# A change to a kernel

A Trainium2 kernel in raw Bass. Each change is traced through the code before it is run; then its result is given, and at the end why.

## The inputs

From the reference program:

~~~python
D_MODEL = 1024
BATCH = 1
SEQ = 256
DEPTH = 1
FOX_HEADS = 8
FOX_HEAD_DIM = 64
FOX_WIDTH = FOX_HEADS * FOX_HEAD_DIM
RET_HEADS = 4
RET_HEAD_DIM = 128
RET_WIDTH = RET_HEADS * RET_HEAD_DIM
MIX_WIDTH = FOX_WIDTH + RET_WIDTH
D_FF = 4 * D_MODEL
Q_BLOCK = 128
RET_CHUNK = 128
ROPE_BASE = 10000.0
EPS = 1e-6
N_MOD = 6
IN_COLS = 4 * FOX_WIDTH + FOX_HEADS + 4 * RET_WIDTH
DEPTH_2 = 2
NSA_HEADS = 8
NSA_KV_GROUPS = 2
NSA_HPG = NSA_HEADS // NSA_KV_GROUPS
NSA_HEAD_DIM = 64
NSA_WIDTH = NSA_HEADS * NSA_HEAD_DIM
NSA_KV_WIDTH = NSA_KV_GROUPS * NSA_HEAD_DIM
NSA_N_KV = 6
CMP_BLOCK = 32
CMP_STRIDE = 16
SEL_BLOCK = 64
SEL_TOP_N = 16
WINDOW = 512
NSA_QBLOCK = 64
POOL_WINDOWS = (2, 4, 8, 16)
POOL_GROUPS = len(POOL_WINDOWS)
POOL_WIDTH = D_MODEL - NSA_WIDTH
POOL_GROUP_DIM = POOL_WIDTH // POOL_GROUPS
A_IN = NSA_WIDTH + NSA_N_KV * NSA_KV_WIDTH + 3 * NSA_HEADS + POOL_WIDTH
GLA_HEADS = 4
GLA_KEY_WIDTH = D_MODEL // 2
GLA_VAL_WIDTH = D_MODEL
GLA_GATE_RANK = 16
def setup_inputs(seed=0):
    out = dict(first_inputs(seed))
    for name, value in second_inputs(seed + 1).items():
        if name != "x":
            out[name + "_2"] = value
    return out
def setup_inputs(seed=0):
    import zlib
    import numpy as np
    out = dict(_drawn_inputs(seed))
    spreads = {}
    factors = {'q_norm_gain': 8.0,
     'k_norm_gain': 8.0,
     'fox_out_gain': 8.0,
     'ret_out_gain': 7.239,
     'a_cmp_pos_2': 7.672,
     'a_cmp_b1_2': 54.69,
     'c_gate_b_2': 5.543}
    for name, (base, spread) in spreads.items():
        noise = np.random.default_rng([zlib.crc32(name.encode()), seed]).standard_normal(out[name].shape)
        drawn = base * np.exp(spread * noise) if base else spread * noise
        out[name] = __import__('jax').numpy.asarray(drawn.astype(out[name].dtype))
    for name, factor in factors.items():
        out[name] = (out[name] * factor).astype(out[name].dtype)
    return out
~~~

## The kernel

This version passes the check below. Parts that the changes do not touch are left out, as marked.

~~~python
from contextlib import ExitStack
import concourse.bass as bass
from concourse import mybir
F32 = mybir.dt.float32
F32R = mybir.dt.float32r
BF16 = mybir.dt.bfloat16
ACT = mybir.ActivationFunctionType
ALU = mybir.AluOpType
AX = mybir.AxisListType.X
P = 128
D = 1024
S = 256
NT = S // P
KC = D // P
FF = 4 * D
# ... lines 16 to 19 left out
TW = 1024
RAW = 6
SPL = 6
LEAD = 3
BLK = 4
KPT = 2
FFB = 256
MLP_STEPS = FF // FFB
MLP_TILES = 4 * MLP_STEPS
# ... lines 29 to 36 left out
T_OUT = T_IN + BLK * len(W_IN)
T_MLP0 = T_OUT + 2 * BLK
T_AIN = T_MLP0 + MLP_TILES
T_AOUT = T_AIN + BLK * len(A_IN)
T_MLP1 = T_AOUT + 2 * BLK
T_CIN = T_MLP1 + MLP_TILES
T_COUT = T_CIN + BLK * len(C_IN)
T_MLP2 = T_COUT + 2 * BLK
# ... lines 45 to 47 left out
ADA_FIRST = 2 * KC
ADA_PE = (4, 6, 15)
ADA_AFTER = [8, 9, 10] + list(range(12, 21)) + list(range(24, 36))
def raw_plan():
    seq = [("ada", n) for n in range(KC)] + [("w", s) for s in range(4)] + [("ada", n) for n in range(KC, ADA_FIRST)]
# ... lines 53 to 59 left out
    assert n == 6 * KC
    return seq
RAW_SEQ = raw_plan()
W_AT = [r for r, (kind, n) in enumerate(RAW_SEQ) if kind == "w"]
ADA_AT = [r for r, (kind, n) in enumerate(RAW_SEQ) if kind == "ada"]
# ... lines 65 to 79 left out
def constants():
# ... lines 81 to 110 left out
    for g, w in enumerate((2, 4, 8, 16)):
# ... lines 112 to 121 left out
def block_program(nc, dram, out):
    with ExitStack() as ctx:
# ... lines 124 to 128 left out
        whi = sb("whi", [P, SPL, TW], F32R)
        wlo = sb("wlo", [P, SPL, TW], F32R)
        x = sb("x", [P, NT, D])
        hT_hi = sb("hT_hi", [P, KC, S], F32R)
        hT_lo = sb("hT_lo", [P, KC, S], F32R)
# ... lines 134 to 138 left out
        uhi = sb("uhi", [P, 2, 512], F32R)
        ulo = sb("ulo", [P, 2, 512], F32R)
        sc = sb("sc", [P, 2, 512])
        pr = sb("pr", [P, 2, 512])
# ... lines 143 to 147 left out
        wsm = sb("wsm", [P, KC, 16])
        wsm_hi = sb("wsm_hi", [P, KC, 16], F32R)
        wsm_lo = sb("wsm_lo", [P, KC, 16], F32R)
        cvec = sb("cvec", [P, 4, KC])
# ... lines 152 to 172 left out
        AT = ctx.enter_context(nc.psum_tensor("AT", [P, 4, 512], F32))
# ... lines 174 to 177 left out
        w_used = sem("w_used")
# ... lines 179 to 204 left out
        relu_done, uhi_done, ulo_done, usq, up_mm, up_tr = [sem(n) for n in (
            "relu_done", "uhi_done", "ulo_done", "usq", "up_mm", "up_tr")]
# ... lines 207 to 219 left out
        def bank(pb, t):
            return PJ[:, 2 * (pb % 2) + t, :]
        B_IN, B_OUT = 0, 8
        B_MLP0, B_AIN = 10, 12
        B_AOUT, B_MLP1, B_CIN = 16, 18, 20
        B_COUT, B_MLP2 = 26, 28
        PROD = {B_OUT: 0, B_MLP0: 1, B_AOUT: 2, B_MLP1: 3, B_COUT: 4, B_MLP2: 5}
        FQ, FK, FV, OG, RV, RG = 0, 512, 1024, 1536, 2048, 2560
        RQ, RK = RG, FK
        VCB, PCT, CSB = 1816, 2328, 2584
        RT_, GVR = 1816, 2840
        N_U = 1304
        N_GT = 1280
        KB, POOLW = 4096, 5056
        LOGA, ST, GB, NG, GW2 = 0, 1024, 4096, 4608, 4864
        S_N1, S_FQ, S_FK, S_FO, S_RO, S_N2, S_LN, S_GO = 0, 2, 18, 34, 50, 58, 62, 70
        GRP = [(0, [0, 1, 2, 3]), (0, [4, 5, 6, 7]), (1, [0, 1]), (1, [2, 3]), (1, [4, 5]), (1, [6, 7])]
        GROUPS = [(br, t, heads) for br in (0, 0, 1) for t, heads in GRP]
        NF = len(GRP)
        S_BANK = [0, 1, 0, 1, 0, 1] + [1] * 12
        NSA_O = (3, 0)
# ... lines 241 to 246 stand in the diff
            if n == 1:
                return AT[:, 2 + t, :]
            return AT[:, 2 * t + j, :]
        u4 = lambda a: a[:, :, :].rearrange("p a (b s) -> p (a b) s", b=2)
        def split_dst(n, j):
            if n in (1, 7) and j == 0:
                return u4(uhi), u4(ulo)
            return hT_hi[:, 4 * j:4 * j + 4, :], hT_lo[:, 4 * j:4 * j + 4, :]
        def in_hT(n, j):
            return not (n in (1, 7) and j == 0)
        T_LAST = {1: T_OUT, 7: T_COUT}
        GLA_E = [(sc[:, 0, :], sc[:, 1, :], pr[:, 0, :]), (prT[:, 0, :], prT[:, 1, :], pr[:, 1, :])]
        raw_slot = lambda r: raw[:, r % RAW, :]
        block = ctx.enter_context(nc.Block())
        @block.sync
        def _(sp):
            def fetch(r, src, view=None):
                if r >= RAW:
                    sp.wait_ge(raw_done, r - RAW + 1)
                dst = raw_slot(r)
# ... lines 267 to 273 left out
            def fetch_ada(r):
                n = RAW_SEQ[r][1]
                rows = slice(n % KC * P, (n % KC + 1) * P)
                if n < ADA_FIRST:
                    fetch(r, dram["w_ada"][0, rows, 0:2 * D].rearrange("p (a b c) -> p a b c", a=2, b=2)[:, :, n // KC, :],
                          lambda d: d.rearrange("p (a c) -> p a c", a=2))
                else:
                    col = ADA_ORDER[n // KC] * D
                    fetch(r, dram["w_ada"][0, rows, col:col + D])
            def proj_tile(w, row, col, n=512):
                src = w[row:row + KPT * P, col:col + n].rearrange("(k p) n -> p k n", p=P)
                return src, lambda d: d.rearrange("p (k n) -> p k n", k=KPT)[:, :, 0:n]
            def fetch_block(w, s0, col, n=512):
                for i in range(BLK):
                    fetch_w(s0 + i, *proj_tile(w, i * KPT * P, col, n))
            def fetch_out(w, s0, row0):
                q = 0
                for half in range(2):
                    for h in range(2):
                        for i in range(2):
                            fetch_w(s0 + q, *proj_tile(w, (row0 + 512 * half) % D + i * KPT * P, 512 * h))
                            q += 1
            w1_view = lambda d: d.rearrange("p (k n) -> p k n", k=4)
            def fetch_mlp(w1, w2, s0):
                at = lambda v, n: bass.ds(v, n) if not isinstance(v, int) else slice(v, v + n)
                def up(j, half):
                    src = w1[half * 512:(half + 1) * 512, at(j * FFB, FFB)]
                    return src.rearrange("(k p) n -> p k n", p=P), w1_view
                def down(j, f):
                    return w2[at(j * FFB + f * P, P), :], None
                def steps(m):
                    return [down(m + 1, 0), down(m + 1, 1), up(m + 3, 0), up(m + 3, 1)]
                for k, f in enumerate([up(0, 0), up(0, 1), up(1, 0), up(1, 1), down(0, 0), down(0, 1), up(2, 0), up(2, 1)]):
                    fetch_w(s0 + k, *f)
                with sp.Fori(0, TURNS) as i:
                    for q in range(TURN):
                        for k, (src, view) in enumerate(steps(i * TURN + q)):
# ... lines 311 to 314 left out
                for k, f in enumerate([down(13, 0), down(13, 1), up(15, 0), up(15, 1),
                                       down(14, 0), down(14, 1), down(15, 0), down(15, 1)]):
                    fetch_w(s0 + MLP_TILES - 8 + k, *f)
            for r in range(KC):
                fetch_ada(r)
            for q, (b, i) in enumerate(FIRST):
                fetch_w(T_IN + q, *proj_tile(dram["w_in"][0], i * KPT * P, W_IN[b]))
            for b, col in list(enumerate(W_IN))[2:]:
                fetch_block(dram["w_in"][0], T_IN + BLK * b, col)
            fetch_out(dram["w_out"][0], T_OUT, 0)
            fetch_mlp(dram["w_mlp_in"][0], dram["w_mlp_out"][0], T_MLP0)
            for b, (col, n) in enumerate(A_IN):
                fetch_block(dram["a_w_in_2"][0], T_AIN + BLK * b, col, n)
            fetch_out(dram["a_w_out_2"][0], T_AOUT, 512)
            fetch_mlp(dram["mlp_w1_2"][0], dram["mlp_w2_2"][0], T_MLP1)
            for b, col in enumerate(C_IN):
                fetch_block(dram["c_w_in_2"][0], T_CIN + BLK * b, col)
            fetch_out(dram["c_w_out_2"][0], T_COUT, 0)
            fetch_mlp(dram["mlp_w1_2"][1], dram["mlp_w2_2"][1], T_MLP2)
            for t in range(NT):
                for j in range(2):
                    sp.wait_ge(src_ready, units(9) + 2 * t + j + 1)
                    sp.dma_start(out[0, rows_of(t), 512 * j:512 * (j + 1)],
# ... lines 338 to 411 left out
        def _(act):
# ... lines 413 to 418 left out
            def hi_to(s1):
                while nxt[0] <= s1:
# ... lines 421 to 423 left out
                    if s >= SPL:
                        act.wait_ge(w_used, s - SPL + 1)
                    nc.scalar.activation(whi[:, s % SPL, :], raw_slot(r), ACT.Copy).then_inc(hi_done, 1)
                    nxt[0] += 1
            def tiles(s0, s1, after, first=()):
                for s in range(s0, s1):
                    if s - s0 not in first:
# ... lines 431 to 434 left out
            def quarter_hi(n, q):
                t, j = QUARTERS[n][q]
                act.wait_ge(tr_done, units(n) + q + 1)
                if n in T_LAST and in_hT(n, j):
                    act.wait_ge(w_used, T_LAST[n])
                nc.scalar.activation(split_dst(n, j)[0][:, :, rows_of(t)],
# ... lines 441 to 454 left out
                for e in es:
                    ins = nc.scalar.activation(e, e, ACT.Exp, scale=-1.0)
                link(ins)
                for e in es:
                    nc.scalar.activation(e, e, ACT.Ln, bias=1.0).then_inc(gt_ln, 1)
            def gate_sig(k, e):
                act.wait_ge(gt_min, k + 1)
                nc.scalar.activation(e, e, ACT.Exp).then_inc(gt_sig, 1)
            def mlp(m, s0):
                j0 = m * MLP_STEPS
                def hi(k, i):
                    s, r = s0 + k, raw_of(s0 + k)
                    act.wait_ge(raw_full[r % RAW], i * (4 * TURN // RAW * 16) + 16 * (r // RAW + 1))
                    act.wait_ge(w_used, i * (4 * TURN) + (s - SPL + 1))
                    nc.scalar.activation(whi[:, s % SPL, :], raw_slot(r), ACT.Copy).then_inc(hi_done, 1)
                def relu(j, i=None):
                    n = j0 + j
                    at = lambda v, d: v if i is None else i * d + v
                    used = s0 + (2 + 2 * j if j < 2 else 4 * j)
                    act.wait_ge(w_used, at(used, 4 * TURN))
# ... lines 475 to 481 stand in the diff
                for t in range(NT):
                    if t == 0:
                        act.wait_ge(up_mm, m + 1)
                        if m:
# ... lines 486 to 492 stand in the diff
                hi_to(s0 + 7)
                relu(1)
                with act.Fori(0, TURNS) as i:
                    for q in range(TURN):
                        for k in range(4):
                            hi(8 + 4 * q + k, i)
                        relu(2 + q, i)
                nxt[0] = s0 + MLP_TILES - 8
                hi_to(s0 + MLP_TILES - 5)
                relu(MLP_STEPS - 2)
                hi_to(s0 + MLP_TILES - 1)
                relu(MLP_STEPS - 1)
            act.dma_start(cvec[:, 0, :], dram["c"].rearrange("a (k p) -> p (a k)", p=P),
                          allow_slow_non_contiguous=True).then_inc(ld_c, 16)
            act.dma_start(bada, dram["b_ada"][:, 0:2 * D]).then_inc(ld_bada, 16)
            act.dma_start(cst[:, 0:C_MIX], dram["const_c"][:, 0:C_MIX]).then_inc(ld_cst, 16)
            for t in range(NT):
                act.dma_start(x[:, t, :], dram["x"][0, rows_of(t), :]).then_inc(ld_x, 16)
            act.wait_ge(ld_c, 16)
            nc.scalar.activation(cvec[:, 1, :], cvec[:, 0, :], ACT.Exp, scale=-1.0).then_inc(exp_c, 1)
# ... lines 513 to 557 left out
            def head_squares(b):
                act.wait_ge(w_used, T_IN + (6, 8)[b])
                for t in range(NT):
                    if b > 0:
                        act.wait_ge(sc_free, 2 * (b - 1) + t + 1)
                    nc.scalar.activation(sc[:, t, :], bank(b, t), ACT.Square).then_inc(sq_done, 1)
# ... lines 564 to 569 left out
            def heads_out(f):
# ... lines 571 to 576 left out
                nc.scalar.activation(dst[:, 4 * j:4 * j + 4, rows_of(t)],
                                     AT[0:64, 2 + f % 2, :].rearrange("d (h s) -> d h s", h=4), ACT.Copy,
                                     scale=gain).then_inc(hd_done, 1)
            def block_out(pb, s_end, col, n=512, scale=1.0):
                act.wait_ge(w_used, s_end)
                for t in range(NT):
                    nc.scalar.activation(proj[:, t, col:col + n], bank(pb, t)[:, 0:n], ACT.Copy, scale=scale)\
                        .then_inc(bank_free[pb % 2], 1)
            def exps(n):
# ... lines 586 to 590 left out
                for u, h in enumerate(heads):
                    ins = nc.scalar.activation(pr[:, n % 2, u * w:(u + 1) * w], AT[:, S_BANK[n], u * w:(u + 1) * w],
# ... lines 593 to 599 left out
            def turned_out(f):
                t = f % 2
                act.wait_ge(rt_tr, f + 1)
                nc.scalar.activation(rows[:, f // 2, :].rearrange("d (h s) -> d h s", h=4)[:, :, rows_of(t)],
# ... lines 604 to 612 left out
            def gates_ln(b, col):
                act.wait_ge(w_used, T_IN + BLK * (b + 1))
                gate_ln([bank(b, t) for t in range(NT)], [proj[:, t, col:col + 512] for t in range(NT)])
# ... lines 616 to 664 left out
            def q_out(f):
                t, j = (f - 3) // 2, (f - 3) % 2
                nt_out(f, qT[0:64, :].rearrange("d (h s) -> d h s", h=8)[:, 4 * j:4 * j + 4, rows_of(t)])
# ... lines 668 to 687 left out
            def u_out():
                act.wait_ge(w_used, T_AIN + 16)
                for t in range(NT):
                    nc.scalar.activation(proj[:, t, N_U:N_U + 512], bank(B_AIN + 3, t), ACT.Copy).then_inc(bank_free[1], 1)
# ... lines 692 to 696 left out
            def pooled_hi():
                for g in range(4):
                    act.wait_ge(py_mm, g // 2 + 1)
                    nc.scalar.activation(u4(uhi)[:, g, :], PJ[:, 2 + g // 2, (g % 2) * S:(g % 2 + 1) * S], ACT.Copy,
                                         scale=pscale[:, g:g + 1]).then_inc(pl_hi, 1)
            def nsa_hi(t):
                act.wait_ge(at_pv, PV_DONE[1][t])
                act.wait_ge(cv_mm, 1)
                act.wait_ge(w_used, T_AOUT)
                nc.scalar.activation(hT_hi[:, 0:4, rows_of(t)], AT[:, NSA_O[t], :].rearrange("p (c s) -> p c s", c=4),
# ... lines 707 to 741 left out
            def gla_ln():
                for t in range(NT):
                    act.wait_ge(z_abs, t + 1)
                    ins = nc.scalar.activation(pr[:, t, :], prT[:, t, :], ACT.Exp, scale=-1.0)
                link(ins)
                for t in range(NT):
                    nc.scalar.activation(prT[:, t, :], pr[:, t, :], ACT.Ln, bias=1.0).then_inc(z_ln, 1)
# ... lines 749 to 758 left out
            def g_out(f):
                act.wait_ge(g_tr, f + 1)
                nc.scalar.activation((qT, kT)[f % 2][:, 0:D].rearrange("d (h s) -> d h s", h=4)[:, :, rows_of(f // 2)],
                                     AT[:, (1, 2, 3, 1)[f], :].rearrange("d (h s) -> d h s", h=4),
                                     ACT.Copy).then_inc(g_trd, 1)
            def gla_squares(t):
                act.wait_ge(go_mm, t + 1)
                for h in range(4):
                    c = slice(256 * (h % 2), 256 * (h % 2 + 1))
                    ins = nc.scalar.activation((sc, pr)[t][:, h // 2, c], AT[:, 2 * t + h // 2, c], ACT.Square,
# ... lines 769 to 771 left out
            def r_ln(j):
                act.wait_ge(w_used, T_CIN + 20 + 4 * j)
                gate_ln([bank(B_CIN + 4 + j, t) for t in range(NT)], [r_at(j, t) for t in range(NT)])
# ... lines 775 to 797 left out
        def _(dve):
# ... lines 799 to 809 left out
            def raw_to(end):
                while nxt[0] < end:
                    r = nxt[0]
                    kind, n = RAW_SEQ[r]
                    if kind == "w":
                        dve.wait_ge(hi_done, n + 1)
                        tt(wlo[:, n % SPL, :], raw_slot(r), whi[:, n % SPL, :].bitcast(F32),
                           ALU.subtract).then_inc(raw_done, 1)
                    else:
# ... lines 819 to 827 left out
                        if n < ADA_FIRST:
                            sums = acc[:, 0:2 * D].rearrange("p (a b c) -> p a b c", a=2, b=2)[:, :, n // KC, :]
                            tile = raw_slot(r).rearrange("p (a c) -> p a c", a=2)
                        else:
                            sums, tile = acc[:, ADA_ORDER[n // KC] * D:(ADA_ORDER[n // KC] + 1) * D], raw_slot(r)
                        c = cvec[:, 3, n % KC:n % KC + 1]
                        if n % KC == 0 and n < ADA_FIRST:
# ... lines 835 to 838 left out
            def tiles(s0, s1, after, first=()):
                for s in range(s0, s1):
                    if s - s0 not in first:
# ... lines 842 to 845 left out
            def quarter_lo(n, q):
                t, j = QUARTERS[n][q]
                dve.wait_ge(hThi_done, units(n) + q + 1)
                hi, lo = split_dst(n, j)
                tt(lo[:, :, rows_of(t)], tr_bank(n, t, j).rearrange("p (c s) -> p c s", c=4),
                   hi[:, :, rows_of(t)].bitcast(F32), ALU.subtract).then_inc(hTlo_done, 1)
# ... lines 852 to 859 left out
            half = lambda j: slice(512 * j, 512 * (j + 1))
            def product_wait(pb, t, h, s_end):
# ... lines 862 to 865 left out
                else:
                    dve.wait_ge(w_used, s_end[h])
            def add_gated(pb, t, h, s_end, gate):
# ... lines 869 to 871 left out
                ins = tt(tmp, bank(pb + h, t), gate[:, half(h)], ALU.mult)
# ... lines 873 to 875 left out
            def ln_half(n, pb, t, h, s_end):
                product_wait(pb, t, h, s_end)
                xs = x[:, t, half(h)]
                stt(xs, xs, ALPHA, bank(pb + h, t), ALU.mult, ALU.add).then_inc(bank_free[(pb + h) % 2], 1)
# ... lines 880 to 908 left out
            def mlp(m, s0):
                j0 = m * MLP_STEPS
                def lo(k, i):
                    s, r = s0 + k, raw_of(s0 + k)
                    dve.wait_ge(hi_done, i * (4 * TURN) + (s + 1))
                    tt(wlo[:, s % SPL, :], raw_slot(r), whi[:, s % SPL, :].bitcast(F32), ALU.subtract)\
                        .then_inc(raw_done, 1)
                def square(j, i=None):
                    n = j0 + j
                    at = lambda v: v if i is None else i * TURN + v
                    dve.wait_ge(relu_done, at(n + 1))
                    if n >= 1:
                        dve.wait_ge(ulo_done, at(n))
                    tt(pr[:, 1, :], pr[:, 0, :], pr[:, 0, :], ALU.mult).then_inc(usq, 1)
                    dve.wait_ge(usq, at(n + 1))
                    dve.wait_ge(uhi_done, at(n + 1))
                    tt(ulo[:, j % 2, :], pr[:, 1, :], uhi[:, j % 2, :].bitcast(F32), ALU.subtract).then_inc(ulo_done, 1)
                lo_to(s0 + 2)
                dve.wait_ge(relu_done, j0 + 1)
                tt(pr[:, 1, :], pr[:, 0, :], pr[:, 0, :], ALU.mult).then_inc(usq, 1)
                lo_to(s0 + 3)
                dve.wait_ge(uhi_done, j0 + 1)
                tt(ulo[:, 0, :], AT[:, 3, :], uhi[:, 0, :].bitcast(F32), ALU.subtract).then_inc(ulo_done, 1)
                lo_to(s0 + 7)
                square(1)
                with dve.Fori(0, TURNS) as i:
                    for q in range(TURN):
                        for k in range(4):
                            lo(8 + 4 * q + k, i)
# ... lines 938 to 940 left out
                square(MLP_STEPS - 2)
                lo_to(s0 + MLP_TILES - 1)
                square(MLP_STEPS - 1)
# ... lines 944 to 947 left out
            nc.vector.tensor_copy(cspread, cvec[:, 3, :].unsqueeze(2).broadcast_to([P, KC, P])).then_inc(cb_done, 1)
            raw_to(KC)
# ... lines 950 to 991 left out
            def head_norm(b, col, sq0):
# ... lines 993 to 999 left out
                for t in range(NT):
                    c = col + 8 * t
                    rstd_wait()
                    tt(heads8(proj[:, t, FQ + 512 * b:FQ + 512 * (b + 1)]), heads8(bank(b, t)),
# ... lines 1004 to 1044 left out
            def out_gates():
                for t in range(NT):
                    ins = gate_min(t, bank(3, t), proj[:, t, OG:OG + 512])
                    dve.wait_ge(gt_min, t + 1)
                    dve.nop().then_inc(bank_free[1], 1)
            def rotate(b, dst, k):
                dve.wait_ge(w_used, T_IN + BLK * (b + 1))
                dve.wait_ge(ld_cst, 32)
                dve.wait_ge(hd_tr, 8)
                for t in range(NT):
                    xh = bank(b, t).rearrange("p (h d) -> p h d", h=4)
# ... lines 1056 to 1066 left out
            def decayed(h):
# ... lines 1068 to 1070 left out
                tt(pr[:, h % 2, 0:S], AT[:, h % 2, 0:S], tab[:, S * h:S * (h + 1)], ALU.mult)
                tt(pr[:, h % 2, S:S + P], AT[:, h % 2, S:S + P], tab[:, S * h:S * h + P], ALU.mult).then_inc(rp_done, 1)
# ... lines 1073 to 1083 left out
            def ret_gates():
                for t in range(NT):
                    o = proj[:, t, FK:FK + 512]
                    gate_min(2 + t, bank(7, t), proj[:, t, RG:RG + 512])
                    tt(o, o, bank(7, t), ALU.mult).then_inc(bank_free[1], 1)
# ... lines 1089 to 1109 left out
31: [ret_gates, ret_final],
# ... lines 1111 to 1209 left out
            def weigh(n):
                br, t, heads = GROUPS[n]
                dve.wait_ge(at_exp, n + 1)
                h = slice(8 * br + heads[0], 8 * br + heads[-1] + 1)
# ... lines 1214 to 1217 left out
                p_ = pr[:, n % 2, :].rearrange("p (u k) -> p u k", u=len(heads))
                tt(p_, p_, wide(v, 512 // len(heads)), ALU.mult).then_inc(at_w, 1)
            def nsa_lo(t):
                dve.wait_ge(on_hi, t + 1)
                tt(hT_lo[:, 0:4, rows_of(t)], AT[:, NSA_O[t], :].rearrange("p (c s) -> p c s", c=4),
                   hT_hi[:, 0:4, rows_of(t)].bitcast(F32), ALU.subtract).then_inc(on_lo, 1)
            def pooled_lo():
                for g in range(4):
                    dve.wait_ge(pl_hi, 2 * (g // 2) + 2)
                    stt(u4(ulo)[:, g, :], PJ[:, 2 + g // 2, (g % 2) * S:(g % 2 + 1) * S], pscale[:, g:g + 1],
                        u4(uhi)[:, g, :].bitcast(F32), ALU.mult, ALU.subtract).then_inc(pl_lo, 1)
# ... lines 1229 to 1308 left out
            logit = lambda j, t: bank(B_CIN + 4 + j, t)
# ... lines 1310 to 1323 left out
            def gla_norm(j, t):
                rstd_wait() if j == 0 else None
                for h in (2 * j, 2 * j + 1):
                    c = slice(256 * (h % 2), 256 * (h % 2 + 1))
# ... lines 1328 to 1358 left out
        @block.tensor
        def _(pe):
            mm = nc.tensor.matmul
            def transposes(n, q, src, waits=()):
                t, j = QUARTERS[n][q]
                pe.wait_ge(src_ready, units(n) + q + 1)
                for s, v in waits:
                    pe.wait_ge(s, v)
                for c in range(4):
                    ins = nc.tensor.transpose(tr_bank(n, t, j)[:, c * P:(c + 1) * P], src(t, 4 * j + c), ident)
                ins.then_inc(tr_done, 1)
            from_x = lambda t, c: x[:, t, c * P:(c + 1) * P]
            from_q = lambda t, c: qT[:, t * D + c * P:t * D + (c + 1) * P]
            from_proj = lambda t, c: proj[:, t, c * P:(c + 1) * P]
            def three(o, a, b, hi, lo, start, stop):
                mm(o, a, hi, start=start, stop=False)
                mm(o, a, lo, start=False, stop=False)
                return mm(o, b, hi, start=False, stop=stop)
            def tile_part(o, s, t, hi, lo, k0, n=512, start=False, stop=False):
                for kk in range(KPT):
                    w = slice(512 * kk, 512 * kk + n)
# ... lines 1380 to 1385 stand in the diff
            def tile_of(pb, s0, i, n=512):
                s = s0 + i
                pe.wait_ge(raw_done, raw_of(s) + 1)
# ... lines 1389 to 1396 stand in the diff
                        turn1()
                    bank_wait(pb, t)
                    for i in range(BLK):
                        if i % 2 == 0:
                            pe.wait_ge(hTlo_done, units(stage) + 2 * t + i // 2 + 1)
                        if t == 0:
                            pe.wait_ge(raw_done, raw_of(s0 + i) + 1)
                        ins = tile_part(bank(pb, t), s0 + i, t, hT_hi, hT_lo, KPT * i, 512, i == 0, i == BLK - 1)
                        if t == NT - 1:
                            ins.then_inc(w_used, 1)
            def out_first(pb, s0, q):
                h, i = q // 2, q % 2
                pe.wait_ge(raw_done, raw_of(s0 + q) + 1)
# ... lines 1410 to 1417 stand in the diff
                if t == 0:
                    pe.wait_ge(raw_done, raw_of(s) + 1)
                ins = tile_part(bank(pb + h, t), s, t, hT_hi, hT_lo, k0 + KPT * i, stop=i == 1)
                if t == NT - 1:
                    ins.then_inc(w_used, 1)
                elif i == 1:
                    ins.then_inc(prod_done, 1)
            def out_second(pb, s0, k0, done, ready, early, t0=0):
                for t in range(t0, NT):
                    pe.wait_ge(done, ready + t + 1)
                    for q in range(4):
                        if t == NT - 1 and q == 3:
                            early()
                        out_tile(pb, s0, k0, t, q)
            def small(n, o, done):
                for t in range(NT):
                    for k in range(KC):
                        ins = three(AT[:, 0, n * t:n * (t + 1)], hT_hi[:, k, rows_of(t)], hT_lo[:, k, rows_of(t)],
                                    wsm_hi[:, k, 0:n], wsm_lo[:, k, 0:n], k == 0, k == KC - 1)
                ins.then_inc(done, 1)
            def mod_bcast(n, bank0):
                pe.wait_ge(raw_done, ADA_AT[KC * n + KC - 1] + 1)
                i = ADA_ORDER[n]
                for j in range(2):
                    ins = mm(AT[:, bank0 + j, :], cst[:, C_TRI + P:C_TRI + 2 * P],
                             acc[:, i * D + 512 * j:i * D + 512 * (j + 1)], start=True, stop=True)
                    ins.then_inc(mod_mm, 1)
            def mlp(m, s0, pb, stage, src, early=None, spare=None):
                j0 = m * MLP_STEPS
                def up_first(t, half):
                    pe.wait_ge(hTlo_done, units(stage) + 2 * t + half + 1)
                    s = s0 + half
                    if t == 0:
                        pe.wait_ge(raw_done, raw_of(s) + 1)
# ... lines 1452 to 1458 stand in the diff
                    elif half == 1:
                        ins.then_inc(up_mm, 1)
                def turn_first():
                    pe.wait_ge(usq, j0 + 1)
                    for f in range(2):
                        for t in range(NT):
                            c = f * S + t * P
                            ins = nc.tensor.transpose(AT[:, 3, c:c + P],
                                                      pr[:, 1, t * FFB + f * P:t * FFB + (f + 1) * P], ident)
                    ins.then_inc(up_tr, 1)
                def up(j, k0, i=None, middle=None):
                    at = lambda v, d: v if i is None else i * d + v
                    if j0 + j >= 2:
                        pe.wait_ge(relu_done, at(j0 + j - 1, TURN))
                    for half in range(2):
                        s = s0 + k0 + half
                        pe.wait_ge(raw_done, at(raw_of(s) + 1, 4 * TURN))
                        if middle and half:
# ... lines 1477 to 1492 stand in the diff
                    return three(bank(pb + h, t), uhi[:, j % 2, c], ulo[:, j % 2, c], whi[:, s % SPL, w],
                                 wlo[:, s % SPL, w], first, last)
                def down(j, k0, i=None, first=False):
                    at = lambda v, d: v if i is None else i * d + v
                    pe.wait_ge(ulo_done, at(j0 + j + 1, TURN))
# ... lines 1498 to 1509 stand in the diff
                up_first(0, 1)
                transposes(stage, 3, src)
                up_first(1, 0)
                up_first(1, 1)
                up(1, 2, middle=turn_first)
                down(0, 4, first=True)
                with pe.Fori(0, TURNS) as i:
                    for q in range(TURN):
                        up(2 + q, 6 + 4 * q, i)
                        down(1 + q, 8 + 4 * q, i)
                up(14, 54)
                down(13, 56)
                up(15, 58)
                if spare:
                    spare()
                for t in range(NT):
                    if t == 0:
                        parts = [(j, f, h) for j in (14, 15) for h in range(2) for f in range(2)]
                    else:
                        parts = [(j, f, h) for h in range(2) for j in (14, 15) for f in range(2)]
                    for j, f, h in parts:
                        s = s0 + (60 if j == 14 else 62) + f
                        last = j == MLP_STEPS - 1 and f == 1
# ... lines 1533 to 1538 left out
                        ins = down_part(j, s, f, t, h, last=last)
                        if t == 0 and last:
                            ins.then_inc(prod_done, 1)
                        elif t == NT - 1 and h == 1:
                            ins.then_inc(w_used, 1)
                        elif t == NT - 1 and last:
                            ins.then_inc(half_done, 1)
            def softmax_scores(n):
# ... lines 1547 to 1552 left out
                for u, h in enumerate(heads):
                    rows = slice(0, 104) if fox else slice(0, 64)
                    q = qT[rows, h * S + t * P:h * S + (t + 1) * P]
                    k0 = h * S if fox else (1024, 1536)[br] + S * (h // 4)
                    o = AT[:, S_BANK[n], u * kw:(u + 1) * kw]
                    mm(o, q, kT[rows, k0:k0 + kw], start=True, stop=False)
                    ins = mm(o[:, kw - P:kw], identb[:, :], negb[:, :], start=False, stop=True)
                ins.then_inc(at_mm, 1)
            def prob_transposes(n):
# ... lines 1562 to 1566 left out
                for c in range(4):
                    ins = nc.tensor.transpose(AT[:, 2, c * P:(c + 1) * P], pr[:, n % 2, c * P:(c + 1) * P], ident)
                ins.then_inc(at_tr, 1)
            def mixer(pb, s0, stage, turn1, cols, between):
                first_block(pb, s0, stage, turn1)
                for b, n in enumerate(cols):
                    for i in range(BLK):
                        if b:
                            tile_of(pb + b, s0 + BLK * b, i, n)
                        if b or i == BLK - 1:
                            for step in between.get(BLK * b + i, ()):
# ... lines 1578 to 1584 left out
            def mod_bias(j):
                pe.wait_ge(ld_bada, 16)
                for i in range(2):
                    c = ADA_ORDER[i] * D + 512 * j
                    mm(mod_at(i), cst[0:1, C_TRI + P:C_TRI + 2 * P], bada[:, c:c + 512], start=True, stop=False)
            def mod_tile(n, i):
# ... lines 1591 to 1593 left out
                return mm(mod_at(i), cspread[:, n % KC, :], raw_slot(r)[:, c:c + 512], start=False, stop=False)
            def mod_sums(n, i):
                pe.wait_ge(raw_done, ADA_AT[n] + 1)
                c = ADA_ORDER[i] * D + 512 * (n // KC)
                mm(mod_at(i), cst[:, C_TRI + P:C_TRI + 2 * P], acc[:, c:c + 512], start=False, stop=True)\
                    .then_inc(mod_mm, 1)
            def first_half(t):
                pe.wait_ge(hTlo_done, units(0) + t + 1)
                for q in range(4):
# ... lines 1603 to 1607 left out
                    ins = tile_part(bank(B_IN + b, t), T_IN + q, t, hT_hi, hT_lo, KPT * i, start=i == 0)
                    if t == NT - 1:
                        ins.then_inc(w_used, 1)
            def second_half(b, t):
                pe.wait_ge(hTlo_done, units(0) + NT + t + 1)
                for q in (4 + 2 * b, 5 + 2 * b):
# ... lines 1614 to 1618 left out
                    ins = tile_part(bank(B_IN + b, t), T_IN + q, t, hT_hi, hT_lo, KPT * i, stop=i == BLK - 1)
                    if t == NT - 1:
                        ins.then_inc(w_used, 1)
            def mod_row_half(j):
                own = [n for n in ADA_PE if n // KC == j]
# ... lines 1624 to 1627 left out
                for i in range(2):
                    mod_sums(max(n for n in range(KC * j, KC * (j + 1)) if n not in own), i)
# ... lines 1630 to 1644 left out
            def cumulate():
                pe.wait_ge(ff_done, 1)
                for p0, c0 in ((64, 0), (96, S)):
                    mm(AT[p0:p0 + 8, 1, c0:c0 + S], lf[:, 4, 0:8], cst[:, C_TRI:C_TRI + S], start=True, stop=False)
                    ins = mm(AT[p0:p0 + 8, 1, c0 + P:c0 + S], lf[:, 4, 8:16], cst[:, C_TRI:C_TRI + P],
# ... lines 1650 to 1669 left out
            def fox_values(n):
# ... lines 1671 to 1677 left out
                for h in heads:
                    for kt in range(t + 1):
                        ins = mm(AT[:, 3, 64 * h:64 * h + 64], prT[:, n % 2, b * P:(b + 1) * P],
# ... lines 1681 to 1700 left out
            def ret_scores(h):
# ... lines 1702 to 1705 left out
                mm(AT[:, h % 2, 0:S], k[:, 0:P], q, start=True, stop=True)
                mm(AT[:, h % 2, S:S + P], k[:, P:S], q[:, P:S], start=True, stop=True).then_inc(rs_mm, 1)
            def ret_values(h):
# ... lines 1709 to 1713 left out
                o = slice(h * P, (h + 1) * P)
                mm(AT[:, 2, o], pr[:, h % 2, 0:P], v(0), start=True, stop=True)
                mm(AT[:, 3, o], pr[:, h % 2, P:S], v(0), start=True, stop=False)
                mm(AT[:, 3, o], pr[:, h % 2, S:S + P], v(1), start=False, stop=True).then_inc(rv_mm, 1)
# ... lines 1718 to 1734 left out
                28: [lambda: ret_values(0), lambda: ret_scores(2), lambda: ret_values(1), lambda: ret_scores(3)],
                29: [lambda: ret_values(2), lambda: ret_values(3)],
                30: [scale_row],
            }
            forget_logits()
            for t in range(NT):
                second_half(1, t)
            cumulate()
            for b in range(2, len(W_IN)):
                for i in range(BLK):
                    tile_of(B_IN + b, T_IN + BLK * b, i)
                    for step in between.get(BLK * b + i, ()):
                        step()
            for q in range(4):
                if q == 0:
                    pe.wait_ge(hTlo_done, units(1) + 2)
                out_first(B_OUT, T_OUT, q)
                if q == 3:
                    shift_row()
                if q == 2:
                    for k in (2, 3):
                        transposes(1, k, from_proj)
            out_second(B_OUT, T_OUT, 4, hTlo_done, units(1) + 2, quarters(2, from_q, (0,), [(mod_row, 6)]))
            def gate_f_row():
                mod_bcast(5, 2)
            mlp(0, T_MLP0, B_MLP0, 2, from_q, quarters(3, from_x, (0, 1)), gate_f_row)
            def nsa_transposes(f):
                if f < 3:
                    pe.wait_ge(bank_free[0], 2 * (B_AIN // 2) + 2)
                    srcs = [proj[:, t, 512 + P * f + 64 * g:512 + P * f + 64 * (g + 1)] for g in range(2) for t in range(NT)]
                elif f < 7:
                    t, j = (f - 3) // 2, (f - 3) % 2
                    pe.wait_ge(bank_free[1], 2 * ((B_AIN + 1) // 2) + 2)
                    if f == 3:
                        pe.wait_ge(c_mm, 1)
                    srcs = [proj[:, t, 64 * (4 * j + a):64 * (4 * j + a + 1)] for a in range(4)]
                else:
                    pe.wait_ge(bank_free[0], 2 * ((B_AIN + 2) // 2) + 2)
                    pe.wait_ge(at_trd, NF + 1)
                    srcs = [proj[:, t, 1024 + 64 * g:1024 + 64 * (g + 1)] for g in range(2) for t in range(NT)]
                if 2 <= f < 7:
                    pe.wait_ge(nt_done, f - 1)
                for c, a in enumerate(srcs):
                    ins = nc.tensor.transpose(AT[0:64, 2 if f == 7 else 2 + f % 2, c * P:(c + 1) * P], a, ident)
                ins.then_inc(nt_tr, 1)
            def compress():
                for i in range(2):
                    pe.wait_ge(kb_done, i + 1)
                    kb = (acc if i == 0 else qT)[0:64, (KB if i == 0 else 0):(KB if i == 0 else 0) + 960]
                    for j in range(32):
                        ins = mm(AT[0:64, 0, 32 * i:32 * i + 30], acc[0:64, 2048 * i + 64 * j:2048 * i + 64 * (j + 1)],
                                 kb[:, 30 * j:30 * (j + 1)], start=j == 0, stop=j == 31)
                ins.then_inc(c_mm, 1)
            def compress2():
                pe.wait_ge(c_gel, 2)
                mm(AT[0:64, 0, 64:94], nsm[:, 66:130], gel[:, 5, 0:30], start=True, stop=True)
                mm(AT[0:HC, 0, 96:160], proj[0:64, 1, GVR:GVR + HC], nsm[:, 130:194], start=True, stop=True)\
                    .then_inc(c2_mm, 1)
            def cmp_scores():
                pe.wait_ge(c2_done, 2)
                pe.wait_ge(nt_done, 7)
                for t in range(NT):
                    for h in range(8):
                        ins = mm(AT[:, 0, 256 + HC * t + NCMP * h:256 + HC * t + NCMP * (h + 1)],
# ... lines 1799 to 1811 left out
            def cmp_values():
                pe.wait_ge(ct_done, 1)
                for t in range(NT):
                    for c in range(4):
                        ins = mm(AT[:, NSA_O[t], c * P:(c + 1) * P], proj[0:HC, 0, VCB + c * P:VCB + (c + 1) * P],
                                 proj[0:HC, 0, PCT + t * P:PCT + (t + 1) * P], start=started(t, {0, 1}), stop=False,
                                 skip_group_check=True)
# ... lines 1819 to 1827 left out
            def nsa_values(n):
# ... lines 1829 to 1835 left out
                for e in range(2):
                    o = AT[64 * e:64 * e + 64, NSA_O[t], :]
                    if t == 0:
                        ins = mm(o[:, c0:c0 + 2 * P].rearrange("d (a s) -> d a s", a=2), proj[:, 0, v0:v0 + 64],
                                 by_parity[:, e], start=started(t, {e}), stop=br == 1, skip_group_check=True)
                    else:
                        for kt in range(NT):
                            ins = mm(o[:, c0:c0 + P], proj[:, kt, v0:v0 + 64],
                                     prT[:, n % 2, (2 * e + kt) * P:(2 * e + kt + 1) * P], start=started(t, {e}),
                                     stop=br == 1 and kt == 1, skip_group_check=True)
                ins.then_inc(at_pv, 1)
            def pool_bands():
# ... lines 1848 to 1850 left out
                for g in range(4):
                    o = PJ[:, g // 2, (g % 2) * S:(g % 2 + 1) * S]
                    u = lambda t: proj[:, t, N_U + P * g:N_U + P * (g + 1)]
                    mm(o, u(0), tab[:, 384 * g:384 * g + S], start=True, stop=False)
                    ins = mm(o[:, P:S], u(1), tab[:, 384 * g + S:384 * (g + 1)], start=False, stop=True)
                    if g % 2:
                        ins.then_inc(pm_mm, 1)
            def pool_mix():
                pe.wait_ge(pm_done, 2)
                for g in range(4):
                    ins = mm(PJ[:, 2 + g // 2, (g % 2) * S:(g % 2 + 1) * S], acc[:, POOLW + P * g:POOLW + P * (g + 1)],
# ... lines 1862 to 1908 left out
            def gate_logits():
                pe.wait_ge(aT_done, 1)
                pe.wait_ge(ld_gla, 80)
                for t in range(NT):
                    mm(AT[:, 2 + t, :], aT[:, rows_of(t)], acc[0:16, GW2:GW2 + 512], start=True, stop=True)\
                        .then_inc(z_mm, 1)
            def cumulated():
                for t in range(NT):
                    pe.wait_ge(loga_done, 2)
                    la = acc[:, LOGA + 512 * t:LOGA + 512 * (t + 1)]
                    mm(AT[:, 2 * t, :], cst[:, C_TRC:C_TRC + P], la, start=True, stop=True)
                    mm(AT[:, 2 * t + 1, :], cst[:, C_SUF:C_SUF + P], la, start=True, stop=True).then_inc(b_mm, 1)
            def chunk_decay():
                pe.wait_ge(eb_done, 2)
                for t in range(NT):
                    for h in range(4):
                        ins = mm(AT[:, 0, 4 * h + 2 * t:4 * h + 2 * t + 2],
# ... lines 1926 to 1939 left out
            def gla_scores(t):
                pe.wait_ge(g_trd, 4)
                for h in range(4):
                    c = slice(h * S + t * P, h * S + (t + 1) * P)
                    ins = mm(AT[:, (2, 3)[t], h * P:(h + 1) * P], kT[:, c], qT[:, c], start=True, stop=True)
                ins.then_inc(ga_mm, 1)
            def gla_update(n):
# ... lines 1947 to 1950 left out
                for j in range(2):
                    if n:
                        pe.wait_ge(st_done, 2 * (n - 1) + j + 1)
                    for h in (2 * j, 2 * j + 1):
                        ins = mm(AT[:, j, 256 * (h % 2):256 * (h % 2 + 1)],
# ... lines 1956 to 1958 left out
            def gla_out(t):
                pe.wait_ge(st_done, 6)
                pe.wait_ge(ga_done, 2)
                for h in range(4):
                    o = AT[:, 2 * t + h // 2, 256 * (h % 2):256 * (h % 2 + 1)]
                    ins = mm(o, prT[:, t, h * P:(h + 1) * P], proj[:, t, 1024 + 256 * h:1024 + 256 * (h + 1)],
                             start=True, stop=False, skip_group_check=True)
                    for half in range(2):
                        n = 2 * t + half
                        if n:
                            c0 = h * S + 64 * n
                            ins = mm(o[64 * half:64 * half + 64, :], qT[:, c0:c0 + 64],
                                     acc[:, ST + D * (n - 1) + 256 * h:ST + D * (n - 1) + 256 * (h + 1)],
                                     start=False, stop=True, skip_group_check=True)
# ... lines 1973 to 2010 left out
~~~

## The check

Each version is built for the chip and then run in the instruction-level simulator with its race detector on. The run must end, and the outputs must be finite and agree with the reference within bounds. A version can fail by a data race, a semaphore race, a deadlock, NaN or inf, wrong values, a read of memory that it has not written, or a refusal by the build. The simulator fills memory that was never written with NaN and refuses most reads of bytes that still belong to an earlier tile.

## Change 1, to the kernel above

~~~diff
--- before.py
+++ after.py
@@ -241,6 +241,10 @@
         PV_DONE = [(2, 6), (14, 18)]
         def rows_of(t):
             return slice(t * P, (t + 1) * P)
+        def up_bank(j, f):
+            return AT[:, (0, 1, 3, 2)[j % 2 + 2 * f], 0:S]
+        def up_both(j):
+            return (AT[:, 1:3, 0:S], AT[:, 0:4:3, 0:S])[1 - j % 2]
         def tr_bank(n, t, j):
             if n == 0:
                 return AT[:, 1 + 2 * t, :]
@@ -475,7 +479,7 @@
                     if n >= 1:
                         act.wait_ge(usq, at(n, TURN))
                         act.wait_ge(uhi_done, at(n, TURN))
-                    nc.scalar.activation(pr[:, 0, :], AT[:, j % 2, :], ACT.Relu).then_inc(relu_done, 1)
+                    nc.scalar.activation(pr[:, 0, :].rearrange("p (f s) -> p f s", f=2), up_both(j), ACT.Relu).then_inc(relu_done, 1)
                     act.wait_ge(relu_done, at(n + 1, TURN))
                     nc.scalar.activation(uhi[:, j % 2, :], pr[:, 0, :], ACT.Square).then_inc(uhi_done, 1)
                 hi_to(s0 + 3)
@@ -486,7 +490,8 @@
                             act.wait_ge(usq, j0)
                     else:
                         act.wait_ge(w_used, s0 + 2)
-                    ins = nc.scalar.activation(pr[:, 0, t * FFB:(t + 1) * FFB], AT[:, 2 * t, 0:FFB], ACT.Relu)
+                    c = slice(t * FFB, (t + 1) * FFB)
+                    ins = nc.scalar.activation(pr[:, 0, c], AT[:, 0, c], ACT.Relu)
                 ins.then_inc(relu_done, 1)
                 act.wait_ge(up_tr, m + 1)
                 nc.scalar.activation(uhi[:, 0, :], AT[:, 3, :], ACT.Copy).then_inc(uhi_done, 1)
@@ -1380,6 +1385,14 @@
                     ins = three(o[:, 0:n], hi[:, k0 + kk, rows_of(t)], lo[:, k0 + kk, rows_of(t)], whi[:, s % SPL, w],
                                 wlo[:, s % SPL, w], start and kk == 0, stop and kk == KPT - 1)
                 return ins
+            def pair_part(outs, s, hi, lo, k0, n=512, start=False, stop=False):
+                for kk in range(KPT):
+                    w = slice(512 * kk, 512 * kk + n)
+                    for p, (a, b) in enumerate(((hi, whi), (hi, wlo), (lo, whi))):
+                        for t, o in enumerate(outs):
+                            ins = mm(o[:, 0:n], a[:, k0 + kk, rows_of(t)], b[:, s % SPL, w],
+                                     start=start and kk == 0 and p == 0, stop=stop and kk == KPT - 1 and p == 2)
+                return ins
             def bank_wait(pb, t):
                 if pb >= 2:
                     pe.wait_ge(bank_free[pb % 2], 2 * (pb // 2) - 1 + t)
@@ -1389,8 +1402,8 @@
                 for t in range(NT):
                     if i == 0:
                         bank_wait(pb, t)
-                    ins = tile_part(bank(pb, t), s, t, hT_hi, hT_lo, KPT * i, n, i == 0, i == BLK - 1)
-                ins.then_inc(w_used, 1)
+                pair_part([bank(pb, t) for t in range(NT)], s, hT_hi, hT_lo, KPT * i, n, i == 0, i == BLK - 1)\
+                    .then_inc(w_used, 1)
             def first_block(pb, s0, stage, turn1):
                 for t in range(NT):
                     if t == 1:
@@ -1410,8 +1423,8 @@
                 for t in range(NT):
                     if i == 0:
                         bank_wait(pb + h, t)
-                    ins = tile_part(bank(pb + h, t), s0 + q, t, u4(uhi), u4(ulo), KPT * i, start=i == 0)
-                ins.then_inc(w_used, 1)
+                pair_part([bank(pb + h, t) for t in range(NT)], s0 + q, u4(uhi), u4(ulo), KPT * i, start=i == 0)\
+                    .then_inc(w_used, 1)
             def out_tile(pb, s0, k0, t, q):
                 h, i = q // 2, q % 2
                 s = s0 + 4 + q
@@ -1452,7 +1465,7 @@
                     for kk in range(4):
                         k = 4 * half + kk
                         w = slice(kk * FFB, (kk + 1) * FFB)
-                        ins = three(AT[:, 2 * t, 0:FFB], hT_hi[:, k, rows_of(t)], hT_lo[:, k, rows_of(t)],
+                        ins = three(AT[:, 0, t * FFB:(t + 1) * FFB], hT_hi[:, k, rows_of(t)], hT_lo[:, k, rows_of(t)],
                                     whi[:, s % SPL, w], wlo[:, s % SPL, w], k == 0, k == KC - 1)
                     if t == NT - 1:
                         ins.then_inc(w_used, 1)
@@ -1477,16 +1490,23 @@
                             middle()
                         for kk in range(4):
                             k = 4 * half + kk
-                            for f in range(2):
-                                o = AT[:, j % 2, f * S:(f + 1) * S]
-                                c = slice(kk * FFB + f * P, kk * FFB + (f + 1) * P)
-                                first = k == 0 and f == 0
-                                last = k == KC - 1
-                                mm(o, whi[:, s % SPL, c], hT_hi[:, k, :], start=first, stop=False, skip_group_check=True)
-                                mm(o, whi[:, s % SPL, c], hT_lo[:, k, :], start=False, stop=False, skip_group_check=True)
-                                ins = mm(o, wlo[:, s % SPL, c], hT_hi[:, k, :], start=False, stop=last,
-                                         skip_group_check=True)
+                            for p, (a, b) in enumerate(((whi, hT_hi), (whi, hT_lo), (wlo, hT_hi))):
+                                for f in range(2):
+                                    c = slice(kk * FFB + f * P, kk * FFB + (f + 1) * P)
+                                    ins = mm(up_bank(j, f), a[:, s % SPL, c], b[:, k, :], start=k == 0 and p == 0,
+                                             stop=k == KC - 1 and p == 2)
                         ins.then_inc(w_used, 1)
+                def down_all(j, s, f, first):
+                    c = [slice(f * S + t * P, f * S + (t + 1) * P) for t in range(NT)]
+                    w = [slice(512 * h, 512 * (h + 1)) for h in range(2)]
+                    for p, (a, b) in enumerate(((uhi, whi), (uhi, wlo), (ulo, whi))):
+                        for t in range(NT):
+                            for h in range(2):
+                                if first and p == 0:
+                                    bank_wait(pb + h, t)
+                                ins = mm(bank(pb + h, t), a[:, j % 2, c[t]], b[:, s % SPL, w[h]], start=first and p == 0,
+                                         stop=False)
+                    return ins
                 def down_part(j, s, f, t, h, first=False, last=False):
                     c = slice(f * S + t * P, f * S + (t + 1) * P)
                     w = slice(512 * h, 512 * (h + 1))
@@ -1498,12 +1518,7 @@
                     for f in range(2):
                         s = s0 + k0 + f
                         pe.wait_ge(raw_done, at(raw_of(s) + 1, 4 * TURN))
-                        for t in range(NT):
-                            for h in range(2):
-                                if first and f == 0:
-                                    bank_wait(pb + h, t)
-                                ins = down_part(j, s, f, t, h, first and f == 0)
-                        ins.then_inc(w_used, 1)
+                        down_all(j, s, f, first and f == 0).then_inc(w_used, 1)
                 transposes(stage, 1, src)
                 up_first(0, 0)
                 transposes(stage, 2, src)
~~~

### Trace

1. Inventory, in diff order.
 - `up_bank` and `up_both` are new views of AT, 256 columns in each of two banks.
 - ACT `relu(j)` reads `up_both(j)` instead of `AT[:, j % 2, :]`, writing pr row 0 through a two-part view.
 - ACT first-step relu reads `AT[:, 0, c]` for both t, where it read banks 0 and 2.
 - `pair_part` is new: hi*hi, hi*lo, lo*hi, with the t loop inside.
 - `tile_of` and `out_first` use it on PJ banks; w_used rises once per tile.
 - `up_first` writes `AT[:, 0, t*FFB:...]`, where it wrote `AT[:, 2 * t, 0:FFB]`.
 - `up` writes `up_bank(j, f)` with starts per bank and without skip_group_check.
 - `down_all` is new; `down` calls it.

2. Do the two helpers name the same banks? For even j, `(0, 1, 3, 2)[0 + 2f]` gives bank 0 for f=0 and bank 3 for f=1; `up_both` takes index 1, `AT[:, 0:4:3, 0:S]`, banks 0 and 3. For odd j the indices 1 and 3 give banks 1 and 2; `up_both` takes `AT[:, 1:3, 0:S]`. Order f0, f1 agrees with pr's "p (f s)" split, 2 x 256 = 512 columns. ACT may read fp32 PSUM with a stepped free dimension; dim 0 stays the partitions. Mapping is consistent.

3. Starts in `up`. k=0, p=0 starts each of two banks for its own f, and p runs 0, 1, 2 outside f. Each bank carries one group from the first matmul to k=7, p=2, so clearing a bank's bits touches no other open group. That accumulates properly.

4. `pair_part`: each o is a separate PJ bank (`2 * (pb % 2) + t`). Start comes at kk=0, p=0 per t; stop at kk=1, p=2. The products match `three`: (hi, whi), (hi, wlo), (lo, whi). Both bank waits run before any matmul of i=0. Could the earlier wait for t=1 block? For pb=2 the values are 1 and 2 on bank_free[0], released by readers of block 0, which was complete before this tile. In `block_out` the t=1 release follows t=0 with no wait between, so nothing there needs the current block. The final matmul's w_used increment covers both t, since matmuls complete in program order.

5. `down_all`: p=0 visits all four (t, h) banks with start, only for j=0, f=0, after bank_wait. Later p accumulate. Operands: (uhi, whi), (uhi, wlo), (ulo, whi), same as `down_part`. The closing steps 14 and 15 still use `down_part` with last. The sum is the same set of terms.

6. First step of `mlp`, banks. PE order: up_first(0,0), transposes, up_first(0,1), transposes, up_first(1,0), up_first(1,1), up(1). The t=0 end does `ins.then_inc(up_mm, 1)`. ACT at t=0 does `act.wait_ge(up_mm, m + 1)` and then reads `AT[:, 0, 0:256]`. PE meanwhile enters up_first(1,0), whose waits are hTlo_done and nothing from this relu, and writes `AT[:, 0, 256:512]` on all four quadrants. Is anything ordering that write with the read? hTlo_done for q=2 and 3 comes from the quarter path, not from this relu (which increments relu_done only after t=1). No printed line orders them. Before the change t=1 went to bank 2. The Trainium skill (PSUM page) says two engines on one bank and quadrant collide even at disjoint columns. This is an unordered bank conflict in bank 0.

7. Next the handover to up(1) and up(2). up(1) writes banks 1 and 2 with no relu wait for m=0; relu's first reads are now in bank 0 only, so those are clear. The transposes' readers of banks 1 and 2 finished by the hTlo_done waits in up_first(1, half). turn_first writes bank 3, whose quarter 3 was covered by the same wait. up(2) writes banks 0 and 3: `relu_done` >= j0+1 frees bank 0, and bank 3 is read by ACT's Copy and DVE's ulo subtract. down(0) ran before up(2) and waits `ulo_done` >= j0+1, which follows uhi_done. Bank 3 is free by then.

8. Steady loop: up(3) waits relu_done j0+2, meaning relu(1) has read banks 1 and 2. up(4) waits j0+3, relu(2), banks 0 and 3. Middle trips hold by the same counts. Last: up(15) waits j0+14, so relu(13) has read banks 1 and 2.

9. What follows up(15)? `if spare: spare()`, and for mlp(0) spare is gate_f_row, `mod_bcast(5, 2)`. That writes `AT[:, 2 + j, :]` for j=0, 1: banks 2 and 3, all 512 columns, start=True. Its only wait is `raw_done` >= ADA_AT[47]+1. Before the change up(14) and up(15) occupied banks 0 and 1, so 2 and 3 were idle. Now up(15), f=1 lies in bank 2, columns 0:256, and up(14), f=1 in bank 3.

10. Has ACT read them by then? relu(15) waits w_used s0+60, raised by up(15)'s final tile (s0+59), which is the matmul directly ahead of mod_bcast on PE. It also waits for usq and uhi_done of step 14. PE has no wait for relu(15) before writing bank 2. relu(14) is no better: up(15) waited for relu(13) only, and down(13) only for ulo of step 13. raw_done for up(15)'s tiles is raised by DVE's lo, and ACT's `hi_to(s0 + MLP_TILES - 5)` for those precedes relu(14), so it does not prove relu(14) done. Later raw items may move the ADA wait but ADA_AT's values are in left-out lines; even so, raw_done by its visible increments follows DVE raw work. Could it imply relu(15)? The last w tile's lo needs `hi_to(s0 + MLP_TILES - 1)`, issued before relu(15), so even that does not order it. The gate row can overwrite up(15)'s upper half before it is read.

11. Weighing. Two unordered PSUM accesses stand in the first MLP: bank 0 between the t=0 relu and up_first(1), present in every mlp, and banks 2 and 3 between mod_bcast and relu(14)/relu(15), with overlapping bytes. The second could also yield wrong values, but the missing order is present on every schedule and a race detector should report it before any output comparison. No build refusal or stuck wait turned up. Forecast: a data race.

Verdict before the run: it fails with a data race (chance of passing: 3 in 100).

### Result

The version failed with a data race.

~~~text
PsumBankConflict: PSUM bank conflict (core 0): Activation READ(AT) and the earlier PE WRITE(AT) both use PSUM bank 4, partitions 0-31, and nothing orders them: the earlier instruction is PE instruction #784 and engine Activation is only synchronized with PE instructions through #772.
Prior Instruction I-5563 :  PE Matmult out=[dt.float32@AT_set+256:[[2048, 128], [1, 256]]] in=[dt.float32r@whi_set+4864:[[6144, 128], [1, 256]], dt.float32r@hT_lo_set+896:[[2048, 128], [1, 128]]] start_tensor_calc=False stop_tensor_calc=False tile_size=(128, 128) tile_position=(0, 0)  update:S[w_used]++1
Current Instruction I-1583 : ACT Activation wait:S[up_mm]>=1 out=[dt.float32@pr_set:[[1024, 128], [1, 256]]] in=[dt.float32@AT_set:[[2048, 128], [1, 256]], 0, 1, 0] func=ActivationFunctionType.Relu 
~~~

## Trying a fix

Step 6 found it: AT bank 0 is the message's bank 4, the Matmult at AT+256 is `up_first(1, ...)`, and the Activation waits only for `up_mm` >= 1. The read must wait for both groups. Step 9's unordered gate row is the same slip at another place.

~~~diff
--- before.py
+++ after.py
@@ -487,8 +487,7 @@
                     if t == 0:
                         act.wait_ge(up_mm, m + 1)
+                        act.wait_ge(w_used, s0 + 2)
                         if m:
                             act.wait_ge(usq, j0)
-                    else:
-                        act.wait_ge(w_used, s0 + 2)
                     c = slice(t * FFB, (t + 1) * FFB)
                     ins = nc.scalar.activation(pr[:, 0, c], AT[:, 0, c], ACT.Relu)
@@ -1772,4 +1771,5 @@
             out_second(B_OUT, T_OUT, 4, hTlo_done, units(1) + 2, quarters(2, from_q, (0,), [(mod_row, 6)]))
             def gate_f_row():
+                pe.wait_ge(relu_done, MLP_STEPS)
                 mod_bcast(5, 2)
             mlp(0, T_MLP0, B_MLP0, 2, from_q, quarters(3, from_x, (0, 1)), gate_f_row)
~~~

`w_used` >= s0 + 2 puts both bank 0 reads after `up_first(1, 1)`, and up(2) already waits for them. `relu_done` >= 16 puts `mod_bcast(5, 2)` after relu(15), whose waits need only tiles through up(15), already issued, so the printed order shows no deadlock. Left-out AT users around the MLPs, and the race detector's handling of the stepped read of banks 0 and 3, remain the risk; neither looks likely to fail. Chance of passing: 86 in 100.

The patched version passed the check.

The run confirms the two added waits together; the patched version was not run on a chip. The race is cured while both first-step groups stay in bank 0, and the order added there is what one shared bank needs. It gives up the overlap of the t=0 relu with `up_first(1, ...)`, and of the gate row with relu(15). No run tested the `gate_f_row` wait alone, so its need rests on the printed waits and on where the left-out lines place `ADA_AT[47]`.

## Why change 1 failed

The rule that decides is the one on the Trainium skill's PSUM page: two engines may not access one bank and quadrant at the same time, and disjoint columns do not help. Before the change, `AT[:, 2 * t, 0:FFB]` put t=1 in bank 2, so ACT could read bank 0 while PE went on. A chip could be harmed whenever the read and the write overlap in time: the page gives a `PSUM_COLLISION` error and mostly wrong data for colliding reads.

The trace in hindsight. The forecast was right, and step 6 decided it: bank, columns, missing wait and rule are those of the message. Rechecked, `relu_done` j0+2, j0+3 and j0+14 and `w_used` s0+60 hold.

The conflict of steps 9 and 10 is not in the message, which names only the first-step conflict. The printed waits support it, though step 10 leaned partly on `ADA_AT` values in left-out lines. The patched version orders it with `relu_done` >= 16, the count after relu(15), the last reader of bank 2. The results leave open whether the checker would have reported it.

To carry over. When a change packs two outputs that used separate PSUM banks into one bank and quadrant, check that the reader of the first output is ordered against the writes of the second, even at disjoint columns. When it moves groups to other banks, check every later writer of those banks, such as `mod_bcast`.
